# A change to a kernel

A Trainium2 kernel in Tile for eight cores. Each change is traced through the code before it is run; then its result is given, and at the end why.

## The inputs

From the reference program:

~~~python
D_MODEL = 1024
BATCH = 1
SEQ = 512
DEPTH = 2
GRID_W = 64
CTX_LEN = 256
HEAD_DIM = 64
A_HEADS = 8
A_KV_HEADS = 2
C_HEADS = 8
C_KV_HEADS = 2
WINDOW = 128
BLOCK = 128
BRANCH_WIDTH = A_HEADS * HEAD_DIM
B_WIDTH = BRANCH_WIDTH
CONV_W = 3
N_BRANCH = 3
N_MOD = 6
ROPE_THETA = 10000.0
PEER_HEADS = 8
N_KEYS = 128
N_EXPERTS = N_KEYS * N_KEYS
PEER_TOPK = 16
PEER_QDIM = 256
PEER_BLOCK = 128
IN_COLS = (A_HEADS + 2 * A_KV_HEADS + C_HEADS + 2 * C_KV_HEADS) * HEAD_DIM + 3 * B_WIDTH + N_BRANCH * D_MODEL
DEEPNORM_ALPHA = (2 * DEPTH) ** 0.25
DEEPNORM_BETA = (8 * DEPTH) ** -0.25
LN_EPS = 1e-6
RMS_EPS = 1e-6
NEG_INF = -1e30
ATTN_SCALE = HEAD_DIM ** -0.5
kernel_name = 'hybrid_dit_gqa_conv_swa_peer'
_drawn_inputs = setup_float32
def setup_float32(seed: int = 0) -> dict:
    key = jax.random.key(0)
    ks = jax.random.split(key, 21)
    L = DEPTH
    D = D_MODEL
    def nrm(k, shape, scale):
        return jax.random.normal(k, shape, jnp.float32) * scale
    return {
        'x': nrm(ks[0], (BATCH, SEQ, D), 1.0),
        'c': nrm(ks[1], (BATCH, D), 1.0),
        'ctx': nrm(ks[2], (BATCH, CTX_LEN, D), 1.0),
        'c_ctx': nrm(ks[3], (D,), 1.0),
        'w_mod': nrm(ks[4], (L, D, N_MOD * D), 0.5 * D ** -0.5),
        'b_mod': nrm(ks[5], (L, N_MOD * D), 0.02),
        'w_in': nrm(ks[6], (L, D, IN_COLS), D ** -0.5),
        'q_norm': 1.0 + nrm(ks[7], (L, HEAD_DIM), 0.02),
        'k_norm': 1.0 + nrm(ks[8], (L, HEAD_DIM), 0.02),
        'conv_w': nrm(ks[9], (L, CONV_W, B_WIDTH), CONV_W ** -0.5),
        'sink': nrm(ks[10], (L, C_HEADS), 0.5),
        'w_branch': nrm(ks[11], (L, N_BRANCH, BRANCH_WIDTH, D), DEEPNORM_BETA * BRANCH_WIDTH ** -0.5),
        'w_out': nrm(ks[12], (L, D, D), DEEPNORM_BETA * D ** -0.5),
        'ln1_g': 1.0 + nrm(ks[13], (L, D), 0.02),
        'ln1_b': nrm(ks[14], (L, D), 0.02),
        'w_pq': nrm(ks[15], (L, D, PEER_HEADS * PEER_QDIM), D ** -0.5),
        'sub_keys': nrm(ks[16], (L, PEER_HEADS, 2, N_KEYS, PEER_QDIM // 2), (PEER_QDIM // 2) ** -0.5),
        'u_tab': nrm(ks[17], (L, N_EXPERTS, D), D ** -0.5),
        'v_tab': nrm(ks[18], (L, N_EXPERTS, D), DEEPNORM_BETA * PEER_HEADS ** -0.5),
        'ln2_g': 1.0 + nrm(ks[19], (L, D), 0.02),
        'ln2_b': nrm(ks[20], (L, D), 0.02),
    }
def setup_float32(seed=0):
    import zlib
    import numpy as np
    out = dict(_drawn_inputs(seed))
    spreads = {}
    factors = {'ctx': 8.0, 'c_ctx': 7.128, 'b_mod': 7.952, 'q_norm': 8.0, 'k_norm': 8.0, 'sink': 64.0}
    for name, (base, spread) in spreads.items():
        noise = np.random.default_rng([zlib.crc32(name.encode()), seed]).standard_normal(out[name].shape)
        drawn = base * np.exp(spread * noise) if base else spread * noise
        out[name] = __import__('jax').numpy.asarray(drawn.astype(out[name].dtype))
    for name, factor in factors.items():
        out[name] = (out[name] * factor).astype(out[name].dtype)
    return out
def setup_inputs():
    return {k: jnp.asarray(v).astype(jnp.bfloat16) for k, v in setup_float32(0).items()}
~~~

## The kernel

This version passes the check below. Parts that the changes do not touch are left out, as marked.

~~~python
import numpy as np
import ml_dtypes
import concourse.bass as bass
from concourse import mybir
from concourse.kernels.custom_comms.mesh import tile_mesh_einops_device
dt = mybir.dt
A = mybir.AluOpType
F = mybir.ActivationFunctionType
X_AX = mybir.AxisListType.X
CORES = ("core_a", "core_b", "hbm")
GROUPS = [list(range(8))]
ALPHA = 4 ** 0.25
BF, HF, FP, I32 = dt.bfloat16, dt.float16, dt.float32, dt.int32
# ... lines 14 to 25 left out
def _tables():
# ... lines 27 to 45 left out
    b16 = np.concatenate(
        [np.eye(128), np.full((128, 128), 1.0 / 1024), blk, mlow, mup, np.broadcast_to(iot, (128, 1024))], axis=1
    ).astype(ml_dtypes.bfloat16)
    bias = np.zeros((128, 2), np.float32)
    bias[:64, 0] = 1e-6
    bias[64:, 0] = 1.0
    bias[:, 1] = 1e-6
    i7 = np.broadcast_to(np.tile(np.arange(128, dtype=np.int32), 2), (128, 256)).copy()
    return h16, b16, bias, i7
def kernel(tc, ins, outs):
    nc = tc.nc
    V, S, PE, SP = nc.vector, nc.scalar, nc.tensor, nc.sync
    pid = SP.partition_id()
# ... lines 59 to 62 left out
    d_h16 = nc.inline_tensor(h16c, name="tab_h16")
    d_b16 = nc.inline_tensor(b16c, name="tab_b16")
    d_i7 = nc.inline_tensor(i7c, name="tab_i7")
    with (
        tc.tile_pool(name="st", bufs=1) as st,
        tc.tile_pool(name="w2", bufs=2) as w2,
        tc.tile_pool(name="ps", bufs=2, space=bass.MemoryType.PSUM) as pp,
        tc.manual_schedule(engines={mybir.EngineType.PE}),
    ):
        def bS(shape, dtype=FP):
            return pp.tile(shape, dtype, name="S", tag="S")
        def bb(shape, dtype=FP):
            return pp.tile(shape, dtype, name="b", tag="b")
        def bh(shape, dtype=FP):
            return pp.tile(shape, dtype, name="h", tag="h")
        todo = []
        def fill(us):
            while us > 0 and todo:
                c, fn = todo.pop(0)
                fn()
                us -= c
# ... lines 84 to 87 left out
        cb = st.tile([128, 640], BF, name="cb")
        iot = st.tile([128, 1024], BF, name="iot")
        win = st.tile([128, 8, 960], BF, name="win")
# ... lines 91 to 94 left out
        ch = st.tile([128, 1152], HF, name="ch")
        i7 = st.tile([128, 256], I32, name="i7")
        i7f = i7[:].bitcast(FP)
        sink = st.tile([128, 2], BF, name="sink")
        uTs = []
        def new_uT():
            uTs.append(st.tile([128, 8, 2048], BF, name="uT", tag="uT"))
        new_uT()
        Xg = [st.tile([128, 8, 384], HF, name=f"Xg{h}") for h in range(2)]
        xa = [st.tile([128, 8, 48], FP, name=f"xa{h}") for h in range(2)]
        hsend = [st.tile([128, 8, 48], HF, name=f"hsend{h}") for h in range(2)]
        cols = st.tile([128, NROW], FP, name="cols")
        modv = [st.tile([128, 8, 12], FP, name=f"mod{L}") for L in range(2)]
# ... lines 108 to 113 stand in the diff
        mlow = cb[:, 384:512]
        mup = cb[:, 512:640]
        iotR = iot[:].rearrange("p (i t) -> p i t", t=8)
        cosT = ch[:, 0:512]
        sinT = ch[:, 512:1024]
        rotm = ch[:, 1024:1152]
        one1 = st.tile([128, 64], HF, name="one1")
        def vtile(shape):
            return w2.tile(shape, BF, name="vt", tag="vt")
        def load_wmod(L):
            tiles = []
            for q in range(2):
                t = vtile([128, 4, 768])
                if L == 1:
                    hold(t[0:1, 0, 0:1])
                SP.dma_start(
                    out=t[:], in_=ins["w_mod"][L, 512 * q : 512 * q + 512, :].rearrange("(k p) c -> p k c", p=128)
                )
                tiles.append(t)
            return tiles
        def load_win(L, part):
            w = ins["w_in"]
            def go(c0, n, src):
                SP.dma_start(
                    out=win[:, :, c0 : c0 + n], in_=w[L, :, bass.ds(src, n)].rearrange("(k p) c -> p k c", p=128)
                )
            if part == 0:
                go(128, 64, kvh * 64 + 512)
# ... lines 142 to 150 stand in the diff
            else:
                for i in range(3):
                    go(576 + 128 * i, 128, pid * 128 + (3072 + 1024 * i))
        def hold(dst):
            nc.gpsimd.tensor_copy(dst, Xg[1][0:1, 0, 0 : dst.shape[-1]])
        def load_wbr(L):
            wb = ins["w_branch"]
            if L == 0:
                for b0 in (0, 64):
                    for q in range(2):
                        hold(wbr[b0 : b0 + 1, q, 0, 0:1])
            SP.dma_start(out=wbr[0:64, 0, :, :], in_=wb[L, 0].rearrange("(r p) c -> p r c", p=64))
            SP.dma_start(out=wbr[64:128, 0, :, :], in_=wb[L, 2].rearrange("(r p) c -> p r c", p=64))
            for b0 in (0, 64):
                SP.dma_start(out=wbr[b0 : b0 + 64, 1, :, :], in_=wb[L, 1].rearrange("(r p) c -> p r c", p=64))
        def load_pq(L):
            if L == 0:
                hold(wpq[0:1, 0, 0:1])
                hold(skr[0:1, 0, 0:1])
                hold(iot[0:1, 0:1])
                SP.dma_start(out=iot[:], in_=d_b16[:, 640:1664])
                hold(i7f[0:1, 0:1])
                SP.dma_start(out=i7[:], in_=d_i7[:, :])
            SP.dma_start(out=wpq[:], in_=ins["w_pq"][L].rearrange("(k p) c -> p k c", p=128))
# ... lines 175 to 183 stand in the diff
                    in_=ins["w_out"][L, 256 * q : 256 * q + 256, :].rearrange("(k p) c -> p k c", p=128),
                )
            return t
        uld = {}
        def u_load(L, i, n, t):
            for j in range(0, n, 2):
                if L == 0 and i < 8:
                    hold(t[0:1, j, 0:1])
                SP.dma_start(
                    out=t[:, j : j + 2, :],
# ... lines 194 to 197 left out
        def u_unit(L, i):
            def f():
                if (L, i) not in uld:
                    u_load(L, i, 4, vtile([128, 4, 1024]))
                ur = uld[L, i]
                tp = bh([128, 8, 128], BF)
                for k in range(8):
                    PE.transpose(tp[:, k, :], ur[:, k * 128 : k * 128 + 128], ident)
                dst = uTs[L][:, :, i * 128 : i * 128 + 128]
                if i % 2 == 0:
                    V.tensor_copy(dst, tp[:])
                else:
                    S.copy(dst, tp[:])
            return (0.55, f)
        def sk_unit():
            def f():
                kp = bh([128, 2, 128], BF)
                for s in range(2):
                    PE.transpose(kp[:, s, :], skr[:, s, :], ident)
                V.tensor_copy(skT[:], kp[:])
            return (0.2, f)
        def mod_mm(L, wm):
# ... lines 220 to 226 left out
            ms = st.tile([128, 6, 2], FP, name=f"ms{L}")
            V.tensor_tensor(
                ms[:], mp[:], cols[:, 16 + 6 * L : 22 + 6 * L].unsqueeze(2).broadcast_to([128, 6, 2]), A.add
            )
            exch(modv[L][:], ms[:].rearrange("p j s -> p (j s)"), repeat="R p f -> S p R f")
        def mvec(L, v):
            flat = modv[L][:].rearrange("p r (j s) -> p (r j) s", s=2)
            return flat[:, 8 * v : 8 * v + 8, :].rearrange("p k s -> p s k")
        def lncol(L, w):
            o = 28 + 16 * w + 8 * L
            return cols[:, o : o + 8].unsqueeze(1).broadcast_to([128, 2, 8])
        def coefs(dst_a, dst_b, L, vsc, vsh, Lg, wg):
# ... lines 239 to 241 left out
            if Lg is None:
                V.tensor_copy(db, mvec(L, vsh))
            else:
                V.tensor_tensor(db, da, lncol(Lg, wg + 1), A.mult)
                V.tensor_tensor(db, db, mvec(L, vsh), A.add)
                V.tensor_tensor(da, da, lncol(Lg, wg), A.mult)
        SEG = ((0, 32), (32, 48))
        def cbc(c, seg, n):
            return c[:, seg * 8 : seg * 8 + 8].unsqueeze(2).broadcast_to([128, 8, n])
        def affine(out, inp, sc, bi, nh):
            tmp = w2.tile([128, 8, 48], FP, name="tmpf")
            for seg, (a, b) in enumerate(SEG):
                if b <= nh:
                    V.tensor_tensor(tmp[:, :, a:b], inp[:, :, a:b], cbc(sc, seg, b - a), A.mult)
                    V.tensor_tensor(out[:, :, a:b], tmp[:, :, a:b], cbc(bi, seg, b - a), A.add)
        def send_x(h, nh):
            src = hsend[h][:] if nh == 48 else hs32[h]
            exch(
                Xg[h][:, :, 0 : 8 * nh], src.rearrange("p k t -> p (k t)"), repeat="R p f -> S p R f",
# ... lines 261 to 263 left out
        ]
        def rsqrt(out, v, nm):
            n = v.shape[-1]
            y = w2.tile([128, n], FP, name=f"rq_y{nm}")
            t = w2.tile([128, n], FP, name=f"rq_t{nm}")
            V.tensor_scalar(y[:].bitcast(I32), v.bitcast(I32), -0.5, 1597463007.0, A.mult, A.add)
            for it in range(2):
                V.tensor_tensor(t[:], y[:], y[:], A.mult)
                V.scalar_tensor_tensor(t[:], t[:], -0.5, v, A.mult, A.mult)
                V.scalar_tensor_tensor(out if it == 1 else y[:], t[:], 1.5, y[:], A.add, A.mult)
# ... lines 274 to 279 stand in the diff
                for seg, (a, b) in enumerate(SEG):
                    if b <= nh:
                        V.tensor_tensor(tmp[:, :, a:b], y[:, :, a:b], cbc(gv, seg, b - a), A.mult)
                V.tensor_tensor(self.r16[:, :, :nh], tmp[:, :, :nh], xa[h][:, :, :nh], A.add)
                S.activation(self.sq[:, :, :nh], self.r16[:, :, :nh], F.Square)
            def stats(self):
                nh = self.nh
                sp = bb([128, 2, nh])
                for k in range(8):
# ... lines 289 to 294 stand in the diff
                self.r = w2.tile([128, 48], HF, name="st_r")
                V.tensor_copy(q[:, :nh], sp[:, 0, :])
                V.tensor_tensor(v[:, :nh], q[:, :nh], q[:, :nh], A.mult)
                V.scalar_tensor_tensor(v[:, :nh], sp[:, 1, :], 1e-6, v[:, :nh], A.add, A.subtract)
                V.tensor_copy(self.m[:, :nh], q[:, :nh])
# ... lines 300 to 305 stand in the diff
                n16 = w2.tile([128, 8, 48], HF, name="n16")
# ... lines 307 to 319 stand in the diff
        SP.dma_start(out=crow[16:28, :], in_=ins["b_mod"][:, :].rearrange("l (k p) -> (l k) p", p=128))
        wm0 = load_wmod(0)
        xin = w2.tile([96, 1024], BF, name="xin", tag="P")
        for h in range(2):
# ... lines 324 to 331 stand in the diff
        SP.dma_start(out=rows[64:66, 0:64], in_=ins["q_norm"][:, :])
        SP.dma_start(out=rows[66:68, 0:64], in_=ins["k_norm"][:, :])
        SP.dma_start(out=rows[68:74, 0:64], in_=ins["conv_w"][:, :, :].rearrange("l i c -> (l i) c"))
# ... lines 335 to 340 stand in the diff
        PE.transpose(cp[:], crow[:], ident[0:28, 0:28])
        V.tensor_copy(cols[:, 0:28], cp[:])
        ce = st.tile([128, 16], FP, name="ce")
        S.activation(ce[:], cols[:, 0:16], F.Tanh, scale=0.5)
        V.tensor_scalar(ce[:], ce[:], 1.0, 0.5, A.add, A.mult)
        V.tensor_tensor(csil[:].rearrange("p s k -> p (s k)"), cols[:, 0:16], ce[:], A.mult)
        mod_mm(0, wm0)
        xp = bS([128, 8, 96], BF)
        for k in range(8):
            PE.transpose(xp[:, k, :], xin[:, k * 128 : k * 128 + 128], ident[0:96, 0:96])
        x16 = [w2.tile([128, 8, 48], HF, name="n16") for h in range(2)]
        for h in range(2):
            V.tensor_copy(x16[h][:], xp[:, :, 48 * h : 48 * h + 48])
            S.mul(xa[h][:], xp[:, :, 48 * h : 48 * h + 48], ALPHA)
        c0a, c0b = coef[:, 0, 0, 0, :], coef[:, 0, 1, 0, :]
        coefs(c0a, c0b, 0, 1, 0, None, 0)
        for h in range(2):
            affine(hsend[h], x16[h], c0a, c0b, 48)
            send_x(h, 48)
        ap = bb([128, NROW - 28], BF)
        PE.transpose(ap[:], rows[:], ident[0 : NROW - 28, 0 : NROW - 28])
        V.tensor_copy(cols[:, 28:NROW], ap[:])
        V.tensor_scalar(alcol[:], cols[:, 28:92], ALPHA, None, A.mult)
# ... lines 364 to 374 stand in the diff
        def layer(L):
            last = L == 1
            nh = 32 if last else 48
            W = 8 * nh
            ng = nh // 16
            c2a, c2b = coef[:, L, 0, 1, :], coef[:, L, 1, 1, :]
            c3a, c3b = coef[:, L, 0, 2, :], coef[:, L, 1, 2, :]
            g1, g2 = coef[:, L, 0, 3, :], coef[:, L, 1, 3, :]
            K16 = st.tile([128, 768], HF, name="K16")
            Q16 = st.tile([128, 768], HF, name="Q16")
# ... lines 385 to 390 left out
            def proj(p, c0, n, h, w):
                for k in range(8):
                    PE.matmul(
                        p[0:n, 0 : 8 * w].rearrange("p (r t) -> p r t", t=w), win[:, k, c0 : c0 + n],
                        Xg[h][:, :, k * 48 : k * 48 + w], start=(k == 0), stop=(k == 7),
                    )
            class QK:
                def __init__(self, c0, h, dst, gcol, w):
# ... lines 399 to 401 left out
                    pv = p[:, : 8 * w].rearrange("p (r t) -> p r t", t=w)
                    self.sq = w2.tile([64, 384], BF, name="sq", tag="sq")
                    self.qn = w2.tile([128, 256], HF, name="qn")
                    S.activation(
                        self.qn[:].rearrange("p (r t) -> p r t", t=32), pv[:, :, 0:32], F.Identity, scale=gcol
                    )
                    S.activation(
                        self.sq[:, 0:256].rearrange("p (r t) -> p r t", t=32), pv[0:64, :, 0:32], F.Square
                    )
                    if w > 32:
                        o = 512 + 128 * h
                        S.activation(
                            self.sq[:, 256:384].rearrange("p (r t) -> p r t", t=16), pv[0:64, :, 32:48], F.Square
                        )
                        V.tensor_scalar(
                            self.dst[:, o : o + 128].rearrange("p (r t) -> p r t", t=16), pv[:, :, 32:48], gcol, None,
# ... lines 418 to 427 left out
                def norm(self):
# ... lines 429 to 434 left out
                    v = w2.tile([128, 4], FP, name="rv")
                    V.tensor_scalar(v[:, :n], ss[:, :n], 1e-6, None, A.add)
                    self.rs = w2.tile([128, 4], FP, name="rs", bufs=4)
                    rsqrt(self.rs[:, :n], v[:, :n], "k")
                    self.nrs = w2.tile([128, 4], FP, name="nrs", bufs=4)
                    V.tensor_scalar(self.nrs[:, :n], self.rs[:, :n], -1.0, None, A.mult)
                    return self.rs
                def scale(self):
                    rb = bb([128, 384])
                    for j in range(3):
                        dg = w2.tile([128, 128], HF, name="dg")
                        V.tensor_scalar(dg[:], ident, self.rs[:, j : j + 1], None, A.mult)
                        PE.matmul(rb[0:64, 128 * j : 128 * j + 128], one1[:, 0:64], dg[:], start=True, stop=True)
                    for o, a, n in ((256 * self.h, 0, 256), (512 + 128 * self.h, 256, 128)):
                        V.tensor_tensor(
                            self.dst[0:64, o : o + n], self.dst[0:64, o : o + n], rb[0:64, a : a + n], A.mult
                        )
# ... lines 452 to 454 left out
            def vproj(h):
# ... lines 456 to 458 left out
                pv = p[:].rearrange("p (r t) -> p r t", t=48)
                S.copy(VT[h][:, 0:256].rearrange("p (r t) -> p r t", t=32), pv[:, :, 0:32])
                S.copy(VT[h][:, 256:384].rearrange("p (r t) -> p r t", t=16), pv[:, :, 32:48])
            def vtrans(h):
                vps = bb([128, 3, 128], BF)
                for j in range(3):
                    PE.transpose(vps[:, j, :], VT[h][:, j * 128 : j * 128 + 128], ident)
                V.tensor_copy(Vt[:, 2 * h : 2 * h + 2, :], vps[:, 0:2, :])
                V.tensor_copy(Vt[:, 4 + h, :], vps[:, 2, :])
            def conv_unit(h):
                def f():
                    p = bh([128, 384])
                    proj(p, 384, 128, h, nh)
                    xbs = w2.tile([64, 384], HF, name="xbs", tag="r16")
                    S.copy(xbs[:, :W], p[64:128, :W])
                    pv = p[0:64, :W].rearrange("p (r t) -> p r t", t=nh)
                    xv = xbs[:, :W].rearrange("p (r t) -> p r t", t=nh)
                    V.tensor_tensor(
                        zt[:, 1 + 256 * h : 257 + 256 * h].rearrange("p (r t) -> p r t", t=32), pv[:, :, 0:32],
                        xv[:, :, 0:32], A.mult,
                    )
                    if not last:
                        V.tensor_tensor(
                            zt[:, 515 + 128 * h : 643 + 128 * h].rearrange("p (r t) -> p r t", t=16), pv[:, :, 32:48],
                            xv[:, :, 32:48], A.mult,
                        )
                return (W / 240, f)
            def gb_unit(h):
                def f():
                    p = bh([128, 384])
                    proj(p, 512, 64, h, nh)
                    S.copy(gbs[:, h, :W], p[0:64, :W])
                return (W / 240, f)
            def conv_finish():
                cw = [cols[0:64, 96 + 3 * L + i : 97 + 3 * L + i] for i in range(3)]
                n = 512 if last else 770
                for j in (0, 513, 514, 771):
                    V.memset(zt[:, j : j + 1], 0.0)
                V.tensor_scalar(ct[:, :n], zt[:, 0:n], cw[0], None, A.mult)
                V.scalar_tensor_tensor(ct[:, :n], zt[:, 1 : n + 1], cw[1], ct[:, :n], A.mult, A.add)
                V.scalar_tensor_tensor(ct[:, :n], zt[:, 2 : n + 2], cw[2], ct[:, :n], A.mult, A.add)
                for h in range(2):
                    yv = ybs[64 * h : 64 * h + 64, :W].rearrange("p (r t) -> p r t", t=nh)
                    gv = gbs[:, h, :W].rearrange("p (r t) -> p r t", t=nh)
                    V.tensor_tensor(
                        yv[:, :, 0:32], gv[:, :, 0:32],
                        ct[:, 256 * h : 256 * h + 256].rearrange("p (r t) -> p r t", t=32), A.mult,
                    )
                    if not last:
                        V.tensor_tensor(
                            yv[:, :, 32:48], gv[:, :, 32:48],
                            ct[:, 514 + 128 * h : 642 + 128 * h].rearrange("p (r t) -> p r t", t=16), A.mult,
                        )
                exch(YB[:, :, :W], ybs[:, :W], repeat="R p f -> S p R f")
            def gate_unit(h, i):
                def f():
                    p = bh([128, 384])
# ... lines 516 to 523 stand in the diff
                k0.rope()
                q0 = QK(0, 0, Q16, qg, nh)
                k1 = QK(128, 1, K16, kg, 48)
                k0.scale()
                q0.norm()
                q0.rope()
                vproj(1)
# ... lines 531 to 546 stand in the diff
                def mk(nm, c0, dst, gcol, w):
                    def f():
                        qk0[nm] = QK(c0, 0, dst, gcol, w)
                    return (1.6, f)
                todo.extend(
                    [
                        mk("k", 128, K16, kg, 48), (1.6, lambda: vproj(0)), (0.1, lambda: qk0["k"].norm()),
                        (0.2, lambda: qk0["k"].rope()), mk("q", 0, Q16, qg, nh), conv_unit(0),
                        (0.3, lambda: qk0["k"].scale()), (0.1, lambda: qk0["q"].norm()),
                        (0.2, lambda: qk0["q"].rope()), gb_unit(0), (0.2, lambda: vtrans(0)),
                    ]
                    + [gate_unit(0, i) for i in range(3)]
# ... lines 559 to 564 stand in the diff
                k1.norm()
                k1.rope()
                q1 = QK(0, 1, Q16, qg, nh)
                conv_unit(1)[1]()
                k1.scale()
                q1.norm()
# ... lines 571 to 579 stand in the diff
                def __init__(self, kind, i):
                    self.kind = kind
                    rs_ = slice(0, 64) if kind == "A" else slice(64, 128)
                    sp = bS([128, 1024])
                    q = Q16[rs_, i * 128 : i * 128 + 128]
                    kts = [4, 5]
                    if i >= 4:
                        PE.matmul(sp[:, 0:256], q, K16[rs_, 512:768], start=True, stop=True)
                    elif kind == "A":
                        kts = [0, 1, 2, 3, 4, 5]
                        PE.matmul(sp[:, 0:512], q, K16[rs_, 0:512], start=True, stop=True)
                        PE.matmul(sp[:, 512:768], q, K16[rs_, 512:768], start=True, stop=True)
                    else:
                        PE.matmul(sp[:, 0:256], q, K16[rs_, 512:768], start=True, stop=True)
                        for j in range(max(0, i - 1), min(3, i + 1) + 1):
                            o = 128 * len(kts)
                            PE.matmul(
                                sp[:, o : o + 128], q, K16[rs_, j * 128 : j * 128 + 128], start=True, stop=(j == i)
                            )
                            if j != i:
                                PE.matmul(sp[:, o : o + 128], ident, mlow if j < i else mup, start=False, stop=True)
# ... lines 601 to 604 left out
                    if kind == "C":
                        m = n + 1
                        PE.matmul(sp[:, n:m], oneb[:], sink[0:1, L : L + 1], start=True, stop=True)
                    sm = w2.tile([128, 4], FP, name="sm", bufs=6)
                    self.sm = sm
                    V.tensor_reduce(sm[:, 0:1], sp[:, 0:m], X_AX, A.max)
# ... lines 611 to 620 left out
                    S.activation(P[:, :m], sp[:, :m], F.Exp, bias=sm[:, 1:2], scale=qs, accum_out=sm[:, 2:3])
# ... lines 622 to 624 left out
                def trans(self):
                    tp = bb([128, 768], BF)
                    for x in range(len(self.kts)):
                        PE.transpose(tp[:, x * 128 : x * 128 + 128], self.P[:, x * 128 : x * 128 + 128], ident)
                    self.PT = w2.tile([128, 1024], BF, name="PT", tag="PT", bufs=3)
                    n = self.n
                    if self.kind == "A":
                        V.tensor_copy(self.PT[:, :n], tp[:, :n])
                    else:
                        S.copy(self.PT[:, :n], tp[:, :n])
                def pv(self, yp):
                    base = 0 if self.kind == "A" else 64
                    for x, kt in enumerate(self.kts):
                        PE.matmul(
                            yp[:, base : base + 64], self.PT[:, x * 128 : x * 128 + 128], Vt[:, kt, base : base + 64],
                            start=(x == 0), stop=(x == len(self.kts) - 1),
                        )
            Ys = [w2.tile([128, 384], BF, name="Ys", tag="Ys") for h in range(2)]
            def pv(aa, cc):
                yp = bh([128, 128])
                aa.pv(yp)
                cc.pv(yp)
                yn = w2.tile([128, 128], BF, name="yn")
                V.tensor_scalar(yn[:, 0:64], yp[:, 0:64], aa.rz(), None, A.mult)
                V.tensor_scalar(yn[:, 64:128], yp[:, 64:128], cc.rz(), None, A.mult)
                return yn
            def put(h, i, yn):
                yt = bh([128, 128], BF)
                PE.transpose(yt[:], yn[:], ident)
                yv = Ys[h][:, :W].rearrange("p (r t) -> p r t", t=nh)
                if i < 4:
                    V.tensor_copy(
                        yv[:, 4 * (i % 2) : 4 * (i % 2) + 4, 0:32], yt[:].rearrange("p (r t) -> p r t", t=32)
                    )
                else:
                    V.tensor_copy(yv[:, :, 32:48], yt[:].rearrange("p (r t) -> p r t", t=16))
            def branch(h):
                sx = bS([128, 1024])
                pa, pc, pq_ = sx[:, 0:W], sx[:, 512 : 512 + W], bb([128, W])
                for r in range(8):
                    PE.matmul(pa, wbr[0:64, 0, r, :], YA[0:64, h, r, :W], start=(r == 0), stop=(r == 7))
                    PE.matmul(pc, wbr[64:128, 0, r, :], YA[64:128, h, r, :W], start=(r == 0), stop=(r == 7))
                hb = slice(64 * h, 64 * h + 64)
                for r in range(8):
                    PE.matmul(pq_[:], wbr[hb, 1, r, :], YB[hb, r, :W], start=(r == 0), stop=(r == 7))
                t0 = w2.tile([128, 384], BF, name="sq", tag="sq")
                t1 = w2.tile([128, 384], BF, name="m1", tag="sqt")
                V.scalar_tensor_tensor(t1[:, :W], gate[h][:, 0, :W], 1.0, pa, A.add, A.mult)
                V.scalar_tensor_tensor(t0[:, :W], gate[h][:, 2, :W], 1.0, pc, A.add, A.mult)
                V.tensor_tensor(t0[:, :W], t0[:, :W], t1[:, :W], A.add)
                V.scalar_tensor_tensor(t1[:, :W], gate[h][:, 1, :W], 1.0, pq_[:], A.add, A.mult)
                ms_ = w2.tile([128, 384], BF, name="ms_", tag="sq")
                V.tensor_tensor(ms_[:, :W], t0[:, :W], t1[:, :W], A.add)
                Mr = w2.tile([128, 384], BF, name="Mr", tag="Ys")
                exch(
                    Mr[:, :W].rearrange("p (r t) -> p r t", t=nh), ms_[:, :W].rearrange("p (r t) -> p r t", t=nh),
                    rearrange="R p S f -> S p R f",
                )
                return Mr
            def mix_out(h, Mr):
                y = bb([128, 8, nh])
                for m in range(8):
                    for r in range(8):
                        PE.matmul(
                            y[:, m, :], wout[:, r, m * 128 : m * 128 + 128], Mr[:, r * nh : r * nh + nh],
                            start=(r == 0), stop=(r == 7),
                        )
                return LayerNorm(h, y, g1, nh)
            def mix_send(h, ln):
                dst = hs32[h] if last else hsend[h]
                ln.finish(c2a, c2b, dst, L, 0, True)
                send_x(h, nh)
            seq = [0, 1, 2, 3] if last else [0, 1, 4, 2, 3, 5]
            nhs = len(seq) // 2
            order = tc.manual_schedule(engines={mybir.EngineType.DVE, mybir.EngineType.Activation})
            order.__enter__()
            cur = (Att("A", seq[0]), Att("C", seq[0]))
# ... lines 702 to 743 stand in the diff
            fill(2 if last else 0.5)
            Mr1 = branch(1)
            GH = [st.tile([128, 16, 384], BF, name="GH0", tag="GH0"), st.tile([128, 16, 384], BF, name="GH1", tag="big")]
            def queries(h):
                q16 = st.tile([128, 2, ng, 8, 16], HF, name="q16")
                for side in range(2):
                    p = bb([128, 8, nh])
                    for k in range(8):
                        PE.matmul(
                            p[:], wpq[:, k, side * 128 : side * 128 + 128],
                            Xg[h][:, :, k * nh : k * nh + nh], start=(k == 0), stop=(k == 7),
                        )
                    S.copy(
# ... lines 757 to 759 left out
            def scores(q16):
                v16 = w2.tile([128, ng, 2, 16], FP, name="v16", tag="t2")
                for j in range(ng):
                    sp = bS([128, 2, 128])
                    for side in range(2):
                        PE.matmul(
                            sp[:, side, :], q16[:, side, j].rearrange("p r t -> p (r t)"), skT[:, side, :],
# ... lines 767 to 770 left out
                    V.scalar_tensor_tensor(
                        pk[:].rearrange("p s n -> p (s n)"), sp[:].rearrange("p s n -> p (s n)").bitcast(I32), -128,
                        i7[:], A.bitwise_and, A.bitwise_or,
                    )
                    for side in range(2):
                        f = pk[:, side, :].bitcast(FP)
                        f2 = pk2[:, side, :].bitcast(FP)
# ... lines 778 to 781 left out
            def select(v16):
# ... lines 783 to 785 left out
                df = st.tile([128, ng * 2, 16], FP, name="df")
                V.tensor_tensor(df[:], fl, fl[:, :, 0:1].broadcast_to([128, ng * 2, 16]), A.subtract)
# ... lines 788 to 797 left out
                for a0, na, nb in ((0, 1, 16), (1, 1, 8), (2, 1, 5), (3, 1, 4), (4, 1, 3)):
                    nc.gpsimd.tensor_tensor(
                        cand[:, :, o : o + nb], kk[:, :, 0, a0 : a0 + 1].broadcast_to([128, ng, nb]),
# ... lines 801 to 803 left out
                for b0 in range(2):
                    nc.gpsimd.tensor_tensor(
                        cand[:, :, o : o + 3], kk[:, :, 0, 5:8],
                        kk[:, :, 1, b0 : b0 + 1].broadcast_to([128, ng, 3]), A.add,
                    )
                    o += 3
                nc.gpsimd.tensor_tensor(
                    cand[:, :, o : o + 8], kk[:, :, 0, 8:16], kk[:, :, 1, 0:1].broadcast_to([128, ng, 8]), A.add
                )
                top = st.tile([128, ng, 16], I32, name="top")
                for j in range(ng):
                    cf = cand[:, j, :].bitcast(FP)
                    tf = top[:, j, :].bitcast(FP)
# ... lines 817 to 826 left out
                kf = st.tile([128, ng, 16], FP, name="kf")
                V.tensor_copy(kf[:], ti[:, 2])
                kd = st.tile([128, ng, 16], FP, name="kd")
                V.tensor_tensor(kd[:], kf[:], kf[:, :, 0:1].broadcast_to([128, ng, 16]), A.subtract)
                S.activation(kd[:], kd[:], F.Tanh, scale=0.5 / 2048)
# ... lines 832 to 834 left out
                zs = st.tile([128, ng, 1], FP, name="zs")
                V.tensor_reduce(zs[:].rearrange("p j o -> p (j o)"), kd[:], X_AX, A.add)
                V.reciprocal(zs[:], zs[:])
                V.tensor_tensor(Wt[:, :, 2, :], kd[:], zs[:].broadcast_to([128, ng, 16]), A.mult)
                return Wt
            def share(Wt):
# ... lines 841 to 852 left out
                exch(D[:, :, :nh], src, rearrange="R (q k) S t -> S (R k) q t", sizes={"q": 3})
                return D
            def dense_group(D, Gs, j):
# ... lines 856 to 858 left out
                def bc(q):
                    return D[:, q, ts].unsqueeze(1).broadcast_to([128, 128, 8])
# ... lines 861 to 863 left out
                def mm():
# ... lines 865 to 867 left out
                    S.copy(Gs[:, :, :, ts].rearrange("p s i t -> p (s i) t"), gp[:].rearrange("p t i -> p i t"))
                return mm
            def dense_send(Gs):
                Gr = w2.tile([128, 8, 16, nh], BF, name="Gr", tag="tw")
                exch(
                    Gr[:].rearrange("p r i t -> p r (i t)"), Gs[:].rearrange("p s i t -> p s (i t)"),
                    rearrange="R p S f -> S p R f",
                )
                return Gr
            def h_unit(h, i):
                def f():
# ... lines 879 to 884 left out
                    S.activation(GH[h][:, i, :W], p[:], F.Gelu)
                return (W / 240, f)
            def weigh(h, Gr):
                for i in range(16):
                    gv = GH[h][:, i, :W].rearrange("p (r t) -> p r t", r=8)
                    V.tensor_tensor(gv, gv, Gr[:, :, i, :], A.mult)
# ... lines 891 to 893 left out
            fill(1.5)
            qq = queries(0)
            ln1 = mix_out(1, Mr1)
            leftover = todo[:]
            todo[:] = leftover + [h_unit(0, i) for i in range(16)]
            fill(max(sum(c for c, _ in leftover), 1.5) + 0.2)
# ... lines 900 to 902 left out
            fill(unit)
            w0 = select(va)
            fill(3 * unit)
            qq = queries(1)
            if not last:
                todo.append((2, mod1))
            todo.extend([h_unit(1, i) for i in range(16)])
            fill(2 * unit)
            vb = scores(qq)
            fill(4 * unit)
            D0 = share(w0)
            w1 = select(vb)
            if not last:
# ... lines 916 to 921 stand in the diff
            Gs0 = new_gs()
            for j in range(nh // 8):
                mm = dense_group(D0, Gs0, j)
                fill(unit)
                mm()
                if j == 1:
                    D1 = share(w1)
            Gr0 = dense_send(Gs0)
            Gs1 = new_gs()
            for j in range(nh // 8):
                mm = dense_group(D1, Gs1, j)
                fill(unit)
# ... lines 934 to 936 left out
            fill(100)
# ... lines 938 to 950 left out
            for mm in range(4):
# ... lines 952 to 954 left out
                if L == 1 and mm < 2:
                    hold(vt[0:1, 0, 0:1])
                SP.dma_start(
# ... lines 958 to 960 left out
            def out_piece(h, mm):
                vt = vpiece[mm]
                fv = fview(fs, h)
                for mi in range(2):
# ... lines 965 to 971 left out
                    (V.tensor_copy if m % 2 else S.copy)(fv[:, :, m, :], fp[:].rearrange("p (r t) -> p r t", t=nh))
                if mm % 2 == 1:
                    q = mm // 2
                    exch(
                        fview(fr, h)[:, :, 4 * q : 4 * q + 4, :].rearrange("p r m t -> p r (m t)"),
                        fv[:, :, 4 * q : 4 * q + 4, :].rearrange("p s m t -> p s (m t)"),
                        rearrange="R p S f -> S p R f",
# ... lines 979 to 989 left out
            def out_send(h, ln):
# ... lines 991 to 996 left out
                def store():
# ... lines 998 to 1004 left out
                    exch(oa[:], os_[:], repeat="R p f -> S p R f")
                    for b0 in range(2):
                        SP.dma_start(
# ... lines 1008 to 1031 left out
            if not last:
                new_uT()
                todo.extend([u_unit(1, i) for i in range(6)])
                next(layers[1])
                todo.extend([u_unit(1, i) for i in range(6, 14)])
                fill(5)
                l1 = out_sum(1)
                fill(2)
                l1.stats()
                out_send(1, l1)
                fill(9)
                u_load(1, 14, 2, st.tile([128, 2, 1024], BF, name="ust", tag="GH0"))
                todo.extend([u_unit(1, i) for i in range(14, 16)])
# ... lines 1045 to 1053 left out
~~~

## The check

Each version is built for the chip and then run in the instruction-level simulator with its race detector on. The run must end, and the outputs must be finite and agree with the reference within bounds. A version can fail by a data race, a semaphore race, a deadlock, NaN or inf, wrong values, a read of memory that it has not written, or a refusal by the build. The simulator fills memory that was never written with NaN and refuses most reads of bytes that still belong to an earlier tile. Tile gives a tile its slot at its first write; tiles of one tag take their slots in the order in which the code first writes them, while other ready work may be reordered; a deadlock over slots is found when the kernel is built.

## Change 1, to the kernel above

~~~diff
--- before.py
+++ after.py
@@ -108,6 +108,7 @@
         coef = st.tile([128, 2, 2, 4, 16], FP, name="coef")
         csil = st.tile([128, 2, 8], HF, name="csil")
         alcol = st.tile([128, 64], FP, name="alcol")
+        warm = st.tile([128, 1], FP, name="warm")
         ident = cb[:, 0:128]
         ones = cb[:, 128:256]
         blk = cb[:, 256:384]
@@ -142,9 +143,10 @@
                 go(192, 64, kvh * 64 + 1280)
                 go(256, 64, kvh * 64 + 640)
                 go(320, 64, kvh * 64 + 1408)
+            elif part == 1:
                 go(0, 64, pid * 64)
                 go(64, 64, pid * 64 + 768)
-            elif part == 1:
+            elif part == 2:
                 go(384, 64, pid * 64 + 2560)
                 go(448, 64, pid * 64 + 1536)
                 go(512, 64, pid * 64 + 2048)
@@ -175,9 +177,8 @@
             SP.dma_start(out=skr[:], in_=ins["sub_keys"][L, 0].rearrange("s n d -> n s d"))
         def load_wout(L):
             t = st.tile([128, 8, 1024], BF, name="wout", tag="big")
-            if L == 0:
-                for q in range(4):
-                    hold(t[0:1, 2 * q, 0:1])
+            for q in range(4):
+                hold(t[0:1, 2 * q, 0:1])
             for q in range(4):
                 SP.dma_start(
                     out=t[:, 2 * q : 2 * q + 2, :],
@@ -274,6 +275,9 @@
         class LayerNorm:
             def __init__(self, h, y, gv, nh):
                 self.h, self.nh = h, nh
+                with tc.high_priority():
+                    self.start(h, y, gv, nh)
+            def start(self, h, y, gv, nh):
                 self.r16 = w2.tile([128, 8, 48], HF, name="r16")
                 self.sq = w2.tile([128, 8, 48], BF, name="sqt")
                 tmp = w2.tile([128, 8, 48], FP, name="tmpf")
@@ -289,6 +293,10 @@
                     PE.matmul(sp[:, 0, :], ones, self.r16[:, k, :nh], start=(k == 0), stop=(k == 7))
                 for k in range(8):
                     PE.matmul(sp[:, 1, :], ones, self.sq[:, k, :nh], start=(k == 0), stop=(k == 7))
+                with tc.high_priority():
+                    self.moments(sp)
+            def moments(self, sp):
+                nh = self.nh
                 self.m = w2.tile([128, 48], HF, name="st_m")
                 v = w2.tile([128, 48], FP, name="st_v")
                 q = w2.tile([128, 48], FP, name="st_q")
@@ -300,6 +308,17 @@
                 V.tensor_scalar(v[:, :nh], v[:, :nh], 1e-6, None, A.max)
                 rsqrt(self.r[:, :nh], v[:, :nh], "ln")
             def finish(self, sc, bi, out, Lg, wg, residual):
+                with tc.high_priority():
+                    n16 = self.normal(sc, bi, out)
+                h, nh = self.h, self.nh
+                if residual:
+                    o = 8 * Lg + 16 * wg
+                    for k in range(8):
+                        S.activation(
+                            xa[h][:, k, :nh], n16[:, k, :nh], F.Identity,
+                            bias=alcol[:, o + 16 + k : o + 17 + k], scale=alcol[:, o + k : o + k + 1],
+                        )
+            def normal(self, sc, bi, out):
                 h, nh = self.h, self.nh
                 mb = self.m[:, :nh].unsqueeze(1).broadcast_to([128, 8, nh])
                 rb = self.r[:, :nh].unsqueeze(1).broadcast_to([128, 8, nh])
@@ -307,13 +326,7 @@
                 V.tensor_tensor(n16[:, :, :nh], self.r16[:, :, :nh], mb, A.subtract)
                 V.tensor_tensor(n16[:, :, :nh], n16[:, :, :nh], rb, A.mult)
                 affine(out, n16, sc, bi, nh)
-                if residual:
-                    o = 8 * Lg + 16 * wg
-                    for k in range(8):
-                        S.activation(
-                            xa[h][:, k, :nh], n16[:, k, :nh], F.Identity,
-                            bias=alcol[:, o + 16 + k : o + 17 + k], scale=alcol[:, o + k : o + k + 1],
-                        )
+                return n16
         SP.dma_start(out=crow[0:8, :], in_=ins["c"][0, :].rearrange("(k p) -> k p", p=128))
         SP.dma_start(out=crow[8:16, :], in_=ins["c_ctx"][:].rearrange("(k p) -> k p", p=128))
         SP.dma_start(out=cb[:, 0:128], in_=d_b16[:, 0:128])
@@ -324,8 +337,6 @@
             SP.dma_start(out=xin[48 * h : 48 * h + 32, :], in_=ins["x"][0, bass.ds(pid * 32 + 256 * h, 32), :])
             SP.dma_start(out=xin[48 * h + 32 : 48 * h + 48, :], in_=ins["ctx"][0, bass.ds(pid * 16 + 128 * h, 16), :])
         load_win(0, 0)
-        SP.dma_start(out=ch[:], in_=d_h16[:, :])
-        SP.dma_start(out=cb[:, 128:640], in_=d_b16[:, 128:640])
         V.memset(rows[:], 1.0)
         V.memset(one1[:], 1.0)
         V.memset(oneb[:], 1.0)
@@ -335,6 +346,10 @@
         for w, nm in enumerate(("ln1_g", "ln1_b", "ln2_g", "ln2_b")):
             SP.dma_start(out=rows[16 * w : 16 * w + 16, :], in_=ins[nm][:, :].rearrange("l (k p) -> (l k) p", p=128))
         SP.dma_start(out=sink[:], in_=ins["sink"][:, :].rearrange("l o -> o l").broadcast_to([128, 2]))
+        SP.dma_start(out=cb[:, 128:640], in_=d_b16[:, 128:640])
+        SP.dma_start(out=ch[:], in_=d_h16[:, :])
+        nc.gpsimd.tensor_copy(win[0:1, 0, 0:128], modv[0][0:1, 0, 0:1].broadcast_to([1, 128]))
+        load_win(0, 1)
         start_order = tc.manual_schedule(engines={mybir.EngineType.DVE, mybir.EngineType.Activation})
         start_order.__enter__()
         cp = bb([128, 28], BF)
@@ -364,11 +379,11 @@
         V.tensor_scalar(cols[:, 92:94], cols[:, 92:94], 0.125, None, A.mult)
         start_order.__exit__(None, None, None)
         hold(win[0:1, 0, 384:576])
-        load_win(0, 1)
+        load_win(0, 2)
         for i in (0, 4):
             u_load(0, i, 4, vtile([128, 4, 1024]))
         hold(win[0:1, 0, 576:960])
-        load_win(0, 2)
+        load_win(0, 3)
         load_wbr(0)
         def mod1():
             mod_mm(1, load_wmod(1))
@@ -516,8 +531,8 @@
                     proj(p, 576 + 128 * i, 128, h, nh)
                     S.activation(gate[h][:, i, :W], p[:, :W], F.Tanh, scale=0.5)
                 return (W / 240, f)
+            YB = st.tile([128, 8, 384], BF, name="YB", tag="six")
             if not last:
-                todo.extend([u_unit(0, i) for i in range(8)])
                 k0 = QK(128, 0, K16, kg, 48)
                 vproj(0)
                 k0.norm()
@@ -531,16 +546,19 @@
                 k1.norm()
                 k1.rope()
                 q1 = QK(0, 1, Q16, qg, nh)
+                conv_unit(0)[1]()
+                k1.scale()
                 vtrans(0)
-                fill(1.1)
-                k1.scale()
-                vtrans(1)
-                fill(1.1)
+                conv_unit(1)[1]()
                 q1.norm()
                 rq = [q0, q1]
                 q1.rope()
-                todo.extend([conv_unit(0), gb_unit(0), conv_unit(1), gb_unit(1), (0, conv_finish)])
+                vtrans(1)
+                gb_unit(0)[1]()
+                gb_unit(1)[1]()
+                conv_finish()
                 todo.extend([gate_unit(0, i) for i in range(3)])
+                todo.extend([u_unit(0, i) for i in range(8)])
                 spare = [sk_unit()] + [gate_unit(1, i) for i in range(3)] + [u_unit(0, i) for i in range(8, 16)]
             else:
                 qk0 = {}
@@ -559,6 +577,7 @@
                 )
                 yield
                 rest, todo[:] = todo[:], []
+                S.activation(warm[:], ce[:, 0:1], F.Exp)
                 spare = [gate_unit(1, i) for i in range(3)]
                 k1 = QK(128, 1, K16, kg, 48)
                 vproj(1)
@@ -571,9 +590,9 @@
                 rq = [qk0["q"], q1]
                 q1.rope()
                 gb_unit(1)[1]()
+                conv_finish()
                 vtrans(1)
-                todo.extend([(0, conv_finish), sk_unit()] + rest)
-            YB = st.tile([128, 8, 384], BF, name="YB", tag="six")
+                todo.extend([sk_unit()] + rest)
             YA = w2.tile([128, 2, 8, 384], BF, name="YA", tag="tw")
             wout = load_wout(L)
             class Att:
@@ -702,42 +721,38 @@
             fill(2)
             ns = len(seq)
             fa, fc = (0.5, 0.5) if last else (1.0, 1.2)
-            prev, pending = None, None
-            st_ = {}
-            for s in range(ns + 2):
-                if s < ns:
-                    aa, cc = cur
-                    aa.trans()
-                    if s + 1 < ns:
-                        na = Att("A", seq[s + 1])
-                    fill(fa)
-                    cc.trans()
-                    if s + 1 < ns:
-                        cur = (na, Att("C", seq[s + 1]))
-                if s == ns:
-                    st_["m0"] = branch(0)
-                if 0 < s <= ns:
+            prev = None
+            for s in range(ns):
+                aa, cc = cur
+                aa.trans()
+                if s + 1 < ns:
+                    na = Att("A", seq[s + 1])
+                fill(fa)
+                cc.trans()
+                if s + 1 < ns:
+                    cur = (na, Att("C", seq[s + 1]))
+                if s > 0:
                     yn = pv(*prev)
-                if s < ns:
-                    fill(fc)
-                if s > 1:
-                    put((s - 2) // nhs, seq[s - 2], pending)
-                    if s - 1 == nhs:
+                fill(fc)
+                if s > 0:
+                    put((s - 1) // nhs, seq[s - 1], yn)
+                    if s == nhs:
                         exch(YA[:, 0, :, :W], Ys[0][:, :W], repeat="R p f -> S p R f")
                         coefs(c2a, c2b, L, 4, 3, L, 0)
                         V.tensor_scalar(g1.rearrange("p (s k) -> p s k", s=2), mvec(L, 2), 0.5, None, A.mult)
                         V.tensor_copy(g2.rearrange("p (s k) -> p s k", s=2), mvec(L, 5))
                         if not last:
                             load_pq(0)
-                prev, pending = (aa, cc), (yn if s > 0 else None)
-                if s == ns - 1:
-                    order.__exit__(None, None, None)
-                if s == ns:
-                    todo[:] = todo + spare
-                    fill(0.5)
+                prev = (aa, cc)
+            yn = pv(*prev)
+            order.__exit__(None, None, None)
+            S.activation(warm[:], ce[:, 0:1], F.Gelu)
+            m0 = branch(0)
+            put(1, seq[-1], yn)
             exch(YA[:, 1, :, :W], Ys[1][:, :W], repeat="R p f -> S p R f")
-            fill(0.3)
-            ln0 = mix_out(0, st_["m0"])
+            todo[:] = todo + spare
+            fill(1.5)
+            ln0 = mix_out(0, m0)
             fill(1.7)
             ln0.stats()
             mix_send(0, ln0)
@@ -916,6 +931,7 @@
                 load_win(1, 0)
                 load_win(1, 1)
                 load_win(1, 2)
+                load_win(1, 3)
                 load_wbr(1)
                 load_pq(1)
             fill(5 * unit)
~~~

### Trace

1. Hunks in order, without judgement.
- `warm`: a new `[128, 1]` FP tile in pool `st`.
- `load_win`: query columns 0:128 become part 1; old parts 1 and 2 become 2 and 3.
- `load_wout`: the four `hold` writes now run for both layers (tag `big`).
- `LayerNorm`: bodies split into `start`, `moments`, `normal`, each under `tc.high_priority()`.
- Start: the `ch` and `cb[:, 128:640]` loads move later; a new GpSimd copy from `modv[0]` into `win[0:1, 0, 0:128]`, then `load_win(0, 1)`. Later calls are renumbered to 2 and 3.
- Layer: `YB` (tag `six`) is created earlier; conv, gb and `conv_finish` run directly; `warm` activations are added.
- Attention loop: `range(ns)`, with the put one trip after its pair; `branch(0)` after the loop.
- Layer 1 prefetch: `load_win(1, 3)` is added.

2. `warm`. It is 4 bytes per partition, so growth is small. It is written by `S.activation(warm[:], ce[:, 0:1], F.Exp)` and by a Gelu form, and nothing printed reads it. `ce` was written by the Tanh and the `tensor_scalar` at the start, long before. The shapes are `[128, 1]` on both sides, in SBUF, legal for ScalarE.

3. `load_win` parts. Are all columns still loaded? Part 0 prints 128:192, 192:256, 256:320 and 320:384. Part 1 covers 0:128, part 2 starts at 384, and the `else` covers 576:960. Layer 0 calls 0, 1, 2, 3; layer 1 calls 0, 1, 2, 3. No column loses its writer.

4. `load_wout` for layer 1. `hold` reads `Xg[1][0:1, 0, ...]`, which `send_x` filled earlier. It writes one element at each of `t[0:1, 0]`, `[0:1, 2]`, `[0:1, 4]`, `[0:1, 6]`, and the four DMAs then overwrite those elements. The operands are SBUF only, legal for GpSimd. These writes take the slot of tag `big`, at the same place in program order as the DMA that took it before.

5. `LayerNorm`. Does every name exist when read? `start` sets `self.r16` and `self.sq`; `stats` passes `sp` to `moments`, which sets `self.m` and `self.r` and takes `nh = self.nh`; `finish` obtains `n16` from `normal`, which now returns it, and resets `h, nh`. The residual activations read `n16` after it is written. Priority changes order only among ready work; data dependencies still hold.

6. Moved constant loads. `ident` is `cb[:, 0:128]`, still loaded early. `ones` and `blk`, in `cb[:, 128:640]`, and the tables in `ch` are now loaded just before `start_order`. The printed first readers after that (`LayerNorm.stats`, the rope tables in layer code) come later in the code.

7. The new GpSimd copy:
`nc.gpsimd.tensor_copy(win[0:1, 0, 0:128], modv[0][0:1, 0, 0:1].broadcast_to([1, 128]))`.
The destination is 128 BF elements on partition 0 and the source one FP element with step 0; both are in SBUF, so engine and memory are legal. Who wrote `modv[0]` before this line? The tile is created as `st.tile([128, 8, 12], FP, name=f"mod{L}")`, and the only printed writer is in `mod_mm`: `exch(modv[L][:], ms[:]..., repeat="R p f -> S p R f")`.

8. Position of that writer. After the copy the code goes `load_win(0, 1)`, `start_order.__enter__()`, `cp = bb(...)`, the transpose of `crow`, `ce`, `csil`, and only then `mod_mm(0, wm0)`. So the write of `modv[0]` follows the read in program order. Could a dependency pull the copy behind the exchange? Tile records dependencies from the access history as instructions are traced. At the copy the history of `modv[0]` holds no write, so no read-after-write edge exists; the later exchange instead becomes a write after this read.

9. Could an earlier hidden line fill `modv[0]`? From its creation to the copy, the omitted spans lie inside function bodies (`u_load`, `mod_mm`, `coefs`) or around `send_x` and the list that closes with `]`. The straight-line start code is printed: DMAs into `crow`, `cb`, the tiles of `wm0`, `xin`, `win`, `rows`, `sink`, `ch`, and memsets of `rows`, `one1`, `oneb`. None names `modv`. The older holds differ: `hold(win[0:1, 0, 384:576])` reads `Xg[1]` after `send_x(h, 48)`, so its source has a writer in the past.

10. Does overwriting rescue it? The two DMAs of part 1 replace all of `win[0:1, 0, 0:128]`, so the copied value would never reach a result. The read still touches bytes with no write, and the tile has not even had the first write that gives it a slot. That is itself a failure under the check.

11. Remaining places. `conv_finish` is now called directly and uses `YB`, which is created before it; in the last layer creation precedes `yield` but claims no slot until a write. Loop with `ns = 6`, `nhs = 3`: at s=1 put(0, seq[0]); at s=3 put(0, seq[2]) and then the exchange of `Ys[0]`, all three blocks written; at s=5 put(1, seq[4]); after the loop put(1, seq[5]) and the second exchange. With `ns = 4`, `nhs = 2`, the exchange is at s=2 after seq[1]. `yn` is always set before its put.

12. Gates in layer 0: three gate units of 1.6 and eight u units of 0.55 make 9.2, against fills of 2 + 6·2.2 = 15.2, so gate 0 precedes `branch(0)`. Then `fill(1.5)` takes the sk unit and one gate-1 unit, and `fill(1.7)` takes the other two, before `branch(1)`. The amount left in `rest` for layer 1 depends on unseen lines, but the fills before `branch(0)` total 2 + 4·1, as before.

13. Weighing. The restructured attention and normalisation hold together on the printed lines. The copy from `modv[0]` is placed ahead of its only writer on every schedule, right at the kernel's start. The forecast is a read of never-written memory; a build refusal of a tile without a slot is the lesser alternative.

Verdict before the run: it reads memory that it has not written, or goes out of bounds (chance of passing: 4 in 100).

### Result

The version read memory that it had not written, or went out of bounds.

~~~text
concourse.bass_interp.WorkerFailure: Worker process crashed during simulation: 1 (exit code 1), 2 (exit code 1), 3 (exit code 1), 4 (exit code 1), 5 (exit code 1), 6 (exit code 1), 8 (exit code 1)
Worker 1 raised RuntimeError: Attempt to read data for sbuf tensor mod0_128 (id: 27) accessed memory that's uninitialized
(The other workers' errors are in this exception's `raised`, and on stderr.)
~~~

## Trying a fix

Steps 7 to 10 found it: the message's `mod0_128` is `modv[0]`, named `mod0`, which the GpSimd copy into `win[0:1, 0, 0:128]` reads before the `exch` in `mod_mm(0, wm0)` fills it. The copy and the load behind it must be traced after that call.

~~~diff
--- before.py
+++ after.py
@@ -349,6 +349,4 @@
         SP.dma_start(out=cb[:, 128:640], in_=d_b16[:, 128:640])
         SP.dma_start(out=ch[:], in_=d_h16[:, :])
-        nc.gpsimd.tensor_copy(win[0:1, 0, 0:128], modv[0][0:1, 0, 0:1].broadcast_to([1, 128]))
-        load_win(0, 1)
         start_order = tc.manual_schedule(engines={mybir.EngineType.DVE, mybir.EngineType.Activation})
         start_order.__enter__()
@@ -361,4 +359,6 @@
         V.tensor_tensor(csil[:].rearrange("p s k -> p (s k)"), cols[:, 0:16], ce[:], A.mult)
         mod_mm(0, wm0)
+        nc.gpsimd.tensor_copy(win[0:1, 0, 0:128], modv[0][0:1, 0, 0:1].broadcast_to([1, 128]))
+        load_win(0, 1)
         xp = bS([128, 8, 96], BF)
         for k in range(8):
~~~

The copy now reads `modv[0]` after the exchange that fills it, and both DMAs of part 1 overwrite elements the copy wrote, so they wait for it. Columns 0:128 still arrive before the query projection. No tile or byte is added. The new risk is a Pool wait on the exchange, but `coefs` already needs the same data before `send_x`. A second fault hidden in the direct `conv_finish` calls or the repeated `hold` writes remains possible. Chance of passing: 83 in 100.

The patched version passed the check.

The run confirms the patch: with the copy and `load_win(0, 1)` traced after `mod_mm(0, wm0)`, the check passes, and no second fault shows in the direct `conv_finish` calls or the `hold` writes. The patched version was not run on a chip. It is a cure, since the source now has its writer in the past, and the intended delay of the query columns, which the change as written did not give, now takes effect. Nothing of the change is given up.

## Why change 1 failed

The rule that decides the case is that Tile takes its edges from the access history as the code is traced: a read traced before its writer gets no edge to it, and the writer is ordered after the read instead. Before the change, part 0 loaded the query columns and no copy stood in front of them.

On a chip (not run) the stale value would go into `win[0:1, 0, 0:128]`, which `go(0, 64, ...)` and `go(64, 64, ...)` then overwrite, so no result would change: only the checker objects, and the chip would merely lose the intended delay.

The trace in hindsight. The forecast was right. Steps 7 to 9 decided it, and they hold. Step 10 also notes correctly that the DMAs of part 1 replace the copied value.

The sums of steps 11 and 12 hold when recounted. Step 12 leaves the layer 1 remainder open.

The result settles step 13's alternative of a build refusal: the program was built, and the simulator stopped at the read. The patched version also clears the doubts over the new loop, the moved tables and the load parts under the check. The trace named no second fault, and none showed.

To carry over. When a dummy copy is added to hold back a DMA until some data arrives, check that the writer of the copy's source comes earlier in the code than the copy; otherwise Tile draws the edge the other way, the copy reads unwritten memory or an older value, and the DMA is not held back until the data arrives.
